# A change to a kernel

A Trainium2 kernel in raw Bass. Each change is traced through the code before it is run; then its result is given, and at the end why.

## The inputs

From the reference program:

~~~python
D_MODEL = 1024
BATCH = 1
SEQ = 512
DEPTH = 2
DEC_BATCH = 8
DEC_SEQ = 1
PAST_LEN = 1024
PAGE_SIZE = 128
F32 = jnp.float32
HEAD_DIM = 64
POOL_WINDOWS = (2, 4, 8, 16)
POOL_GROUPS = len(POOL_WINDOWS)
POOL_DIM = D_MODEL // 4
POOL_GROUP = POOL_DIM // POOL_GROUPS
POOL_BUF = max(POOL_WINDOWS) - 1
NSA_DIM = D_MODEL - POOL_DIM
NSA_HEADS = NSA_DIM // HEAD_DIM
NSA_KV_HEADS = 4
NSA_REP = NSA_HEADS // NSA_KV_HEADS
KV_DIM = NSA_KV_HEADS * HEAD_DIM
CMP_LEN = 32
CMP_STRIDE = 16
SLC_LEN = 64
SLC_TOP = 16
WINDOW = 512
QBLOCK = 128
IN_DIM_EVEN = POOL_DIM + NSA_DIM + 6 * KV_DIM + 3 * NSA_HEADS
RWKV_HEAD = 64
RWKV_HEADS = D_MODEL // RWKV_HEAD
DECAY_LORA = 64
AAA_LORA = 64
MV_LORA = 32
GATE_LORA = 128
LN_X_EPS = 64e-5
D_FF = 4 * D_MODEL
PLE_DIM = 256
RMS_EPS = 1e-6
N_EVEN = (DEPTH + 1) // 2
N_ODD = DEPTH // 2
NEG_INF = -1e30
SEL_BIG = 1e9
kernel_name = 'pool_nsa_rwkv7_hybrid_step'
~~~

The reference program's inputs, by name, type and shape:

~~~text
x_prompt: float32 [1, 512, 1024]
x_sample: float32 [8, 1, 1024]
cache_k: float32 [1, 80, 128, 2, 4, 64]
cache_v: float32 [1, 80, 128, 2, 4, 64]
page_table: int32 [8, 8]
state_win_k: float32 [1, 8, 512, 4, 64]
state_win_v: float32 [1, 8, 512, 4, 64]
state_pool: float32 [1, 8, 15, 256]
state_shift: float32 [1, 8, 1024]
state_wkv: float32 [1, 8, 16, 64, 64]
p_prompt: float32 [2, 1, 512, 256]
p_sample: float32 [2, 8, 1, 256]
norm_mix: float32 [2, 1024]
norm_mlp: float32 [2, 1024]
norm_ple: float32 [2, 1024]
mlp_w1: float32 [2, 1024, 4096]
mlp_w2: float32 [2, 4096, 1024]
ple_proj: float32 [2, 256, 1024]
ple_gate: float32 [2, 1024, 1024]
even_w_in: float32 [1, 1024, 2596]
even_w_out: float32 [1, 1024, 1024]
pool_w: float32 [1, 4, 64, 64]
pool_scale: float32 [1, 256]
q_gain: float32 [1, 64]
k_gain: float32 [1, 3, 64]
cmp_pe: float32 [1, 2, 32, 64]
cmp_w: float32 [1, 2, 32, 64, 64]
rwkv_mu: float32 [1, 6, 1024]
rwkv_wr: float32 [1, 1024, 1024]
rwkv_wk: float32 [1, 1024, 1024]
rwkv_wv: float32 [1, 1024, 1024]
rwkv_wo: float32 [1, 1024, 1024]
rwkv_w0: float32 [1, 1024]
rwkv_w1: float32 [1, 1024, 64]
rwkv_w2: float32 [1, 64, 1024]
rwkv_a0: float32 [1, 1024]
rwkv_a1: float32 [1, 1024, 64]
rwkv_a2: float32 [1, 64, 1024]
rwkv_v0: float32 [0, 1024]
rwkv_v1: float32 [0, 1024, 32]
rwkv_v2: float32 [0, 32, 1024]
rwkv_g1: float32 [1, 1024, 128]
rwkv_g2: float32 [1, 128, 1024]
rwkv_kk: float32 [1, 1024]
rwkv_ka: float32 [1, 1024]
rwkv_rk: float32 [1, 16, 64]
rwkv_lnw: float32 [1, 1024]
rwkv_lnb: float32 [1, 1024]
~~~

## The kernel

This version passes the check below. Parts that the changes do not touch are left out, as marked.

~~~python
import math
from contextlib import ExitStack
import numpy as np
import concourse.bass as bass
from concourse import mybir
F32 = mybir.dt.float32
F32R = mybir.dt.float32r
I32 = mybir.dt.int32
ALU = mybir.AluOpType
ACT = mybir.ActivationFunctionType
AX = mybir.AxisListType
D, SEQ, NS, PAST, PAGE = 1024, 512, 8, 1024, 128
# ... lines 13 to 19 left out
CL, CS = 32, 16
NC_P = SEQ // CS - 1
NC_S = PAST // CS - 1
# ... lines 23 to 27 left out
CH = 64
# ... lines 29 to 78 left out
    same = (np.arange(NS)[None, :] == s[:, None])
# ... lines 80 to 94 left out
    lv = []
# ... lines 96 to 98 left out
    lv = np.stack(lv, 1).astype(np.float32)
# ... lines 100 to 106 left out
def build(nc, a, o):
    with ExitStack() as top:
        sb = lambda ctx, name, shape, dt=F32: ctx.enter_context(nc.sbuf_tensor(name, shape, dt))
        layer0_sems = []
        in_layer0 = []
        def sem(name):
            if not in_layer0:
                return top.enter_context(nc.semaphore(name))
            layer0_sems.append(nc.alloc_semaphore(name=name))
            return layer0_sems[-1]
        P = top.enter_context(nc.psum_tensor("P", [128, 8, 512], F32))
# ... lines 118 to 239 left out
        def weight_head(act, u, units, ws):
# ... lines 241 to 245 left out
            act.activation(ws[:, u % 2, 0, :], ring[:, u % RING, :], ACT.Copy).then_inc(whead_ready, 1)
# ... lines 247 to 249 left out
        def first_head(act, u, i, ws):
            src, dst = first_quarter(u, i)
            if i == 0:
                act.wait_ge(weight_in[u % RING], 16 * (u // RING + 1))
            act.activation(ws[dst(0)], ring[src], ACT.Copy).then_inc(whead_part if i < 3 else whead_ready, 1)
        def first_rest(pool, u, i, part, ws):
            src, dst = first_quarter(u, i)
# ... lines 257 to 270 left out
        def split_head(act, src, dst):
            act.activation(dst, src, ACT.Copy).then_inc(xhead_ready, 1)
        def split_rest(dve, n, src, xh, dst):
            dve.wait_ge(xhead_ready, n + 1)
            dve.tensor_tensor(dst, src, xh.bitcast(F32), ALU.subtract).then_inc(xsplit_ready, 1)
# ... lines 276 to 278 left out
        def norm_act(act, i, e, dst, halves_of=None, units=None, ws=None):
            for k in range(KC):
                act.activation(dst[:, k, :], h[:, k, :], ACT.Square).then_inc(sq_ready, 1)
# ... lines 282 to 297 left out
        def norm_dve(dve, step, i, dst, col, halves_of=None, n=0):
# ... lines 299 to 310 left out
        def late_act(act, at, k, tile_no, col, hi):
            sq = full[:, 2, :] if k == 0 else full[:, 3 + k % 2, :]
            act.wait_ge(tile_free, tile_no + 1)
            if k >= 3:
                act.wait_ge(summed, KC * at + k - 2)
            act.activation(sq, h[:, k, :], ACT.Square).then_inc(squared, 1)
            act.activation(hi[:, k, :], h[:, k, :], ACT.Copy, scale=vec[:, col + k:col + k + 1]).then_inc(xhead_ready, 1)
        def late_dve(dve, at, k, x0, col, hi, lo):
# ... lines 319 to 322 left out
            if k == 0:
                dve.wait_ge(squared, KC * at + 1)
                dve.sem_inc(summed, 1)
            else:
                dve.wait_ge(squared, KC * at + k + 1)
                dve.wait_ge(summed, KC * at + k)
                dve.tensor_tensor(full[:, 2, :], full[:, 2, :], full[:, 3 + k % 2, :], ALU.add).then_inc(summed, 1)
        def late_pe(pe, at, bank):
            pe.wait_ge(summed, KC * (at + 1))
# ... lines 332 to 343 left out
        def tail(layer, u0):
            HC = FF // 128 // 2
            with ExitStack() as ctx:
# ... lines 347 to 458 left out
                def _(dve):
                    step = Chain(dve, dve_step, "dve")
                    def add_product_tile(t, m):
                        dve.wait_ge(tile_done, t + m + 1)
                        hv = halves(h[:, m, :])
                        dve.tensor_tensor(hv, hv, tile(t + m), ALU.add).then_inc(tile_free, 1)
# ... lines 465 to 510 left out
        def layer0():
            with ExitStack() as c0:
                xn = full
                Z = sb(c0, "Z", [128, 20, T])
# ... lines 515 to 519 left out
                KB = lambda b, gp: 8 + 2 * b + gp
# ... lines 521 to 559 left out
                with ExitStack() as c1:
# ... lines 561 to 572 left out
                    SS = spare[:, 0:NCOL]
# ... lines 574 to 581 left out
        def project_in(xn, Z, gates, cw, pe_, cmp_in):
            with ExitStack() as ctx:
# ... lines 584 to 610 left out
                with nc.Block(no_gpsimd_drain=True) as block:
# ... lines 612 to 615 left out
                    def _(sp):
# ... lines 617 to 623 left out
                        for dst, src in ((wgl, "wgl"), (to_rows, "to_rows"), (from_rows, "from_rows")):
                            sp.dma_start(dst, a[src]).then_inc(stage_in, 16)
# ... lines 626 to 655 left out
                    def _(act):
                        step = Chain(act, act_step, "act")
                        norm_act(act, i, e, xn, xs, units, ws)
                        for m in range(20):
                            act.wait_ge(tile_done, first + m + 1)
                            act.activation(halves(Z[:, m, :]), tile(first + m), ACT.Copy).then_inc(tile_free, 1)
# ... lines 662 to 690 left out
        def pool_and_values(mix, Z, Vt, Vn, pages, page_number, load_rows, raw, kwin, kv_stored, cw, pe_, KB,
                            QA, QZ, QG, cmp_in, peb_done, cmp_done, q_ready):
            with ExitStack() as ctx:
# ... lines 694 to 713 left out
                with nc.Block(no_gpsimd_drain=True) as block:
# ... lines 715 to 730 left out
                    def _(pe):
# ... lines 732 to 751 left out
                        for l in range(CL):
                            for kv in range(2):
                                src = Z[:, KB(kv, 0):KB(kv, 0) + 2, l:l + CS * (NC_P - 1) + 1:CS]
# ... lines 755 to 768 left out
                    def _(act):
                        for b in range(2):
                            for gp in range(2):
                                act.wait_ge(turned, 2 * b + gp + 1)
                                act.activation(Vt[:, b, :, gp * 128:(gp + 1) * 128],
                                               P[:, 2 * b + gp, :].rearrange("p (t d) -> p t d", t=NQ),
                                               ACT.Copy).then_inc(vcopied, 1)
                        act.wait_ge(turned, 5)
                        act.activation(Vn[:, :, :], P[0:NS, 4, :].rearrange("p (b d) -> p b d", b=2),
                                       ACT.Copy).then_inc(vcopied, 1)
                    @block.vector
                    def _(dve):
# ... lines 781 to 787 left out
                        src = ext
                        for gi, w in enumerate(W):
                            dst = (wa, wb)[gi % 2]
# ... lines 791 to 795 left out
                            src = dst
# ... lines 797 to 826 left out
        def compress_and_score(Z, gates, KCb, VCt, VCp, PcT, KB, cw, raw, kwin, QA, QZ, QG, SS, rows_in, peb_done,
                               cmp_done, q_ready, rows_taken, prompt_scores_of_pair, kv_stored, page_number, load_rows,
                               bias, dist, own_sample, small):
            with ExitStack() as ctx:
# ... lines 831 to 870 left out
                with nc.Block(no_gpsimd_drain=True) as block:
                    @block.sync
                    def _(sp):
# ... lines 874 to 879 left out
                        for s in range(2, NS):
# ... lines 881 to 884 left out
                            if s == 2:
                                sp.dma_start(bias, a["sbias"]).then_inc(stage_in, 16)
                                sp.dma_start(dist, a["dist"]).then_inc(stage_in, 16)
                                for dst, src in small:
                                    sp.dma_start(dst[:, :], a[src]).then_inc(stage_in, 16)
                    @block.tensor
                    def _(pe):
# ... lines 892 to 906 left out
                        def compress(s, half):
# ... lines 908 to 915 left out
                            for phase in range(CS // 2 * half, CS // 2 * half + CS // 2):
                                for l in (phase, phase + CS):
                                    for kv in range(2):
                                        src = lay[:, kv, phase, :, l // CS:l // CS + NC_S]
# ... lines 920 to 1034 left out
                    def _(act):
# ... lines 1036 to 1043 left out
                        def copy_values(s):
                            act.wait_ge(bank3_written, R_V[s])
                            act.activation(VCt[0:NC_S, s, :], P[0:NC_S, 3, 0:256], ACT.Copy).then_inc(bank3_read, 1)
# ... lines 1047 to 1058 left out
                        act.activation(VCp[:, :], P[:, 3, 0:256], ACT.Copy).then_inc(bank3_read, 1)
# ... lines 1060 to 1101 left out
                    def _(dve):
# ... lines 1103 to 1108 left out
                        def evict(s):
# ... lines 1110 to 1112 left out
                            for kv, dst in ((0, KCb), (1, VCb)):
                                dve.tensor_scalar(dst[:, s, :, 0:nc_],
                                                  P[:, 4 + 2 * kv + n % 2, 0:2 * nc_].rearrange("p (g c) -> p g c", g=2),
                                                  peb[:, kv:kv + 1], None, ALU.add).then_inc(cmp_free, 1)
# ... lines 1117 to 1205 left out
        def attention(mix, Z, gates, Vt, Vn, VCt, VCp, PcT, KB, pages, bias, dist, samegs, blockno, own_head, SS,
                      s_done, prompt_scores_of_pair):
            with ExitStack() as ctx:
# ... lines 1209 to 1214 left out
                S = sb(ctx, "S_", [128, SB, 4, 512])
# ... lines 1216 to 1235 left out
                with nc.Block(no_gpsimd_drain=True) as block:
# ... lines 1237 to 1346 left out
                    def _(act):
# ... lines 1348 to 1361 left out
                        def copies(v):
# ... lines 1363 to 1365 left out
                            for g2 in range(2):
                                act.wait_ge(t_done, 2 * v + g2 + 1)
                                act.activation(PT[:, v % 2, g2, 0:n], P[:, 4 + g2, 0:n], ACT.Copy).then_inc(t_copied, 1)
                        def copy_sample_rows(k):
                            act.wait_ge(pturned, k + 1)
                            if k < 3:
                                act.activation(SPT[:, 4 * k:4 * k + 4, :], P[:, 7, :].rearrange("p (i c) -> p i c", i=4),
                                               ACT.Copy).then_inc(spt_copied, 1)
                            else:
                                act.activation(SPT[0:NC_S, 12, :], P[0:NC_S, 7, 0:128], ACT.Copy)
                                act.activation(SPT[0:NS, 13:15, :], P[0:NS, 7, 128:384].rearrange("p (b c) -> p b c", b=2),
                                               ACT.Copy).then_inc(spt_copied, 1)
# ... lines 1378 to 1401 left out
                    def _(dve):
# ... lines 1403 to 1414 left out
                        def bias_and_maximum(w):
# ... lines 1416 to 1420 left out
                            for g2 in range(2):
                                slope = float(SLOPE[(2 * gp + g2) * REP + r])
                                dve.scalar_tensor_tensor(
                                    out=S[:, w % SB, 2 * g2:2 * g2 + 2, 0:n],
                                    in0=dist[:, 512 - n:512].unsqueeze(1).to_broadcast([128, 2, n]), scalar=slope,
                                    in1=P[:, 2 * g2:2 * g2 + 2, 0:n], op0=ALU.mult, op1=ALU.add)\
# ... lines 1427 to 1446 left out
                        def take_samples(e):
                            dve.wait_ge(pv_done, e + 1)
                            for g in range(GROUPS):
                                r = slice(32 * g, 32 * g + REP)
# ... lines 1451 to 1453 left out
                        def choose_blocks():
# ... lines 1455 to 1457 left out
                            step(dve.tensor_reduce(score, imp[:, 4:60].rearrange("p (b c) -> p b c", c=4), AX.X, ALU.add))
                            step(dve.tensor_tensor(score, score, imp[:, 3:56:4], ALU.add))
# ... lines 1460 to 1465 left out
                            step(dve.tensor_tensor(sel, sel, score.unsqueeze(2).to_broadcast([128, 14, 64]), ALU.add))
                        add = lambda c, n, ps: step(dve.tensor_tensor(SS[:, c:c + n], ps, bias[:, c:c + n], ALU.add))
# ... lines 1468 to 1470 left out
                        add(C_CMP, NC_S, fac[:, :])
                        maximum(0)
                        add(C_NSLC, NS, P[:, 5, 64:72])
                        add(C_NWIN, NS, P[:, 5, 72:80])
                        step(dve.tensor_tensor(gall[:, :, :], P[:, 7, 384:420].rearrange("p (h b) -> p h b", b=3),
                                               own_head[:, :].unsqueeze(2).to_broadcast([128, HEADS, 3]), ALU.mult))
                        step(dve.tensor_reduce(grow[:, :], gall[:, :, :].rearrange("p h b -> p b h"), AX.X, ALU.add))
# ... lines 1478 to 1507 left out
        def layer1():
            with ExitStack() as c0:
                R = full
                with ExitStack() as c1:
                    K, V, L, N_ = (sb(c1, n, [128, KC, T]) for n in ("K", "V", "L", "N_"))
# ... lines 1513 to 1516 left out
                    kk_root = sem("kk_root")
                    mix_and_project(R, K, V, L, N_, twa, tg, wa2, inv, kk_root)
                    A = sb(c1, "A", [128, KC, T])
                    with ExitStack() as c2:
# ... lines 1521 to 1527 stand in the diff
                        chunks(R, K, V, L, A, N_, twa, start)
                    sample_state(R, K, V, L, A, N_)
                    output(R, K, V, L, A, tg)
        def mix_and_project(R, K, V, xn, xx, twa, tg, wa2, inv, kk_root):
            with ExitStack() as ctx:
# ... lines 1533 to 1537 left out
                low = [Vf[:, at:at + KC * 256].rearrange("p (k c) -> p k c", k=KC) for at in (0, KC * T // 2)]
# ... lines 1539 to 1551 left out
                PROJ = ((2, K, R), (0, R, V), (3, V, V))
# ... lines 1553 to 1565 left out
                with nc.Block(no_gpsimd_drain=True) as block:
                    @block.sync
                    def _(sp):
                        for dst, src in ((low[0][:, :, 0:64], a["rwkv_w1"]), (low[0][:, :, 64:128], a["rwkv_a1"]),
# ... lines 1570 to 1572 left out
                            sp.dma_start(dst, src).then_inc(stage_in, 16)
# ... lines 1574 to 1620 left out
                    def _(act):
                        def heads(j):
                            src = PROJ[j][2]
                            for k in range(KC):
# ... lines 1625 to 1629 left out
                                split_head(act, src[:, k, :], xm[0][:, k, :])
                        def keys(m):
# ... lines 1632 to 1635 left out
                            act.activation(N_[:, m, :], K[:, m, :], ACT.Copy, scale=vec[:, c:c + 1]).then_inc(kk_ready, 1)
# ... lines 1637 to 1640 left out
                        for rows, dst, b, f in ((slice(0, 64), twa, 0, ACT.Tanh), (slice(64, 128), twa, 0, ACT.Copy),
                                                (slice(0, 128), tg, 2, ACT.Sigmoid)):
                            act.activation(halves(dst[rows, :]), P[rows, low_bank + b:low_bank + b + 2, 0:HT], f)\
                               .then_inc(low_free, 1)
                        for j, (_, dst, _) in enumerate(PROJ):
                            for u in range(4):
                                if u == 3 and j < 2:
                                    heads(j + 1)
                                for m in (2 * u, 2 * u + 1):
                                    act.wait_ge(tile_done, firsts[j] + m + 1)
                                    act.activation(halves(dst[:, m, :]), tile(firsts[j] + m), ACT.Copy)\
# ... lines 1652 to 1660 left out
                    def _(dve):
# ... lines 1662 to 1665 left out
                        def mix(j, k):
                            c = V_MU + KC * PROJ[j][0] + k
                            dve.wait_ge(xx_ready, k + 1)
                            dve.scalar_tensor_tensor(out=PROJ[j][2][:, k, :], in0=xx[:, k, :], scalar=vec[:, c:c + 1],
                                                     in1=xn[:, k, :], op0=ALU.mult, op1=ALU.add).then_inc(mixed, 1)
# ... lines 1671 to 1706 left out
        def rates(R, K, L, A, N_, twa, wa2, inv, kk_root, start):
            with ExitStack() as ctx:
# ... lines 1709 to 1733 left out
                with nc.Block(no_gpsimd_drain=True) as block:
                    @block.sync
                    def _(sp):
                        sp.dma_start(from_rows[:, :, :], a["from_rows"]).then_inc(rows_in_, 16)
                        sp.dma_start(start["restart"][:, :, :], a["restart"]).then_inc(stage_in, 16)
                        sp.dma_start(start["ident2"][:, :], a["ident2"]).then_inc(stage_in, 16)
                    @block.gpsimd
                    def _(pool):
                        pool.memset(start["S"][:, :, :], 0.0).then_inc(start["s_ready"], 1)
                        pool.memset(start["Y"][:, :, :, :, :], 0.0).then_inc(start["y_zero"], 1)
# ... lines 1744 to 1749 left out
                    def _(pe):
# ... lines 1751 to 1757 left out
                        def low_products(turn):
                            for x in turn:
                                bank_free(x)
                            for hf in range(2):
                                for x in turn:
                                    r = slice(0, 64) if x[0] == "w" else slice(64, 128)
# ... lines 1764 to 1782 left out
                    def _(act):
                        for x in low:
                            dst, col = (L, V_W0) if x[0] == "w" else (A, V_A0)
                            m = x[1]
                            act.wait_ge(lo_done, low_no[x])
                            act.activation(halves(dst[:, m, :]), P[:, bank(x):bank(x) + 2, 0:HT], ACT.Sigmoid,
# ... lines 1789 to 1793 left out
                    def _(dve):
# ... lines 1795 to 1799 left out
                        def key_scale(m):
# ... lines 1801 to 1803 left out
                            dve.tensor_scalar(s[:, m % 2, :], A[:, m, :], vec[:, V_KA + m:V_KA + m + 1],
                                              not_ka[:, m:m + 1], ALU.mult, ALU.add).then_inc(s_made, 1)
# ... lines 1806 to 1808 left out
                        dve.tensor_scalar(not_ka[:, :], vec[:, V_KA:V_KA + KC], -1.0, 1.0, ALU.mult, ALU.add)\
# ... lines 1810 to 1821 left out
        def decays(dve, step, c, L, start):
# ... lines 1823 to 1825 left out
            step(dve.tensor_scalar(Ls[:, :, 1:], L[:, :, c * CH:(c + 1) * CH], -math.exp(-0.5), None, ALU.mult))
            dve.tensor_tensor_scan(flat(Lc), flat(start["restart"][:, :, :]), flat(Ls), 0.0, ALU.mult, ALU.add)\
               .then_inc(start["ls_ready"], 1)
        def chunks(R, K, V, L, A, N_, twa, start):
            with ExitStack() as ctx:
                tri = twa[:, 0:128]
                level = twa[:, 128:512].rearrange("p (l t) -> p l t", l=6)
                ident2, E, Y, S = (start[n] for n in ("ident2", "E", "Y", "S"))
# ... lines 1834 to 1836 left out
                AR = sb(ctx, "AR", [128, 2, KC, 2, CH])
                BK = sb(ctx, "BK", [128, 2, KC, CH])
                G = sb(ctx, "G", [128, 2, 2, KC, 2, CH])
                assert U_WO % RING == RING - 1
                spare = ring[:, 0:RING - 1, :].rearrange("p r c -> p (r c)")
# ... lines 1842 to 1851 stand in the diff
                         "tu_ready uf_ready xl_ready x_done x_ready sa_done sa_ready o_done s_done o_read")
                ls_ready, ep_done, em_done, s_ready, y_zero = \
                    (start[n] for n in ("ls_ready", "ep_done", "em_done", "s_ready", "y_zero"))
                (til_ready, g_done, g_ready, tm_done, tm_ready, y_done, y_ready, tu_done,
                 tu_ready, uf_ready, xl_ready, x_done, x_ready, sa_done, sa_ready, o_done, s_done, o_read) = \
                    (sem("w_" + n) for n in names.split())
                state["stage"] += 32
                landed = state["stage"]
# ... lines 1860 to 1865 stand in the diff
                tu_no = lambda c, lv, hf: 2 * (c * (LEV + 1) + lv) + hf + 1
                with nc.Block(no_gpsimd_drain=True) as block:
                    @block.sync
                    def _(sp):
                        for dst, src in ((tri, "tri"), (level, "level")):
                            sp.dma_start(dst, a[src]).then_inc(stage_in, 16)
# ... lines 1872 to 1876 left out
                    def _(pe):
                        def scores(c, q):
# ... lines 1879 to 1883 left out
                            for n in range(4):
                                for p, r in half_rows:
# ... lines 1886 to 1890 left out
                        def turn(c, j):
                            pe.wait_ge(g_ready, 4 * c + j + 1)
                            for n in range(KC):
                                for p, r in half_rows:
                                    x = V[r, n, c * CH:(c + 1) * CH] if j == 0 else BK[r, j - 1, n, :]
                                    mm = pe.matmul(P[r, G_BANK[j], n * CH:(n + 1) * CH], x, ident2[r, :],
                                                   start=True, stop=True)
                            mm.then_inc(tm_done, 1)
                        def times_t(c, lv):
                            pe.wait_ge(xl_ready, c * (LEV + 1) + lv + 1)
# ... lines 1901 to 1925 stand in the diff
                            pe.wait_ge(s_ready, c + 1)
                            pe.wait_ge(g_ready, 4 * c + 4)
                            pe.wait_ge(tm_ready, 3 * c + 3)
                            if c:
                                pe.wait_ge(o_read, c)
                            for n in range(KC):
                                at = slice(n * CH, (n + 1) * CH)
                                for p, r in half_rows:
                                    pe.matmul(P[r, 4, at], AR[r, c % 2, n, 0, :], S[r, n, :], start=True, stop=False)
                                for p, r in half_rows:
                                    mm = pe.matmul(P[r, 4, at], G[r, c % 2, 1, n, 0, :], tm[r, c % 2, 0, n, :],
                                                   start=False, stop=True)
# ... lines 1938 to 1944 stand in the diff
                                    mm = pe.matmul(P[r, 5, n * CH:(n + 1) * CH], Uf[r, n, :], X[r, n, :],
                                                   start=True, stop=True)
                            mm.then_inc(sa_done, 1)
                        def o_part(c, hf):
                            pe.wait_ge(sa_ready, c + 1)
                            for n in range(4 * hf, 4 * hf + 4):
                                at = slice(n * CH, (n + 1) * CH)
                                for p, r in half_rows:
                                    pe.matmul(P[r, 4, at], S[r, n, :], AR[r, c % 2, n, 1, :], start=True, stop=False)
                                for p, r in half_rows:
                                    pe.matmul(P[r, 4, at], SA[r, n, :], G[r, c % 2, 0, n, 1, :],
                                              start=False, stop=False)
                                for p, r in half_rows:
                                    mm = pe.matmul(P[r, 4, at], tm[r, c % 2, 0, n, :], G[r, c % 2, 1, n, 1, :],
# ... lines 1959 to 1961 left out
                        def s_part(c):
                            for n in range(KC):
                                at = slice(n * CH, (n + 1) * CH)
                                for p, r in half_rows:
                                    pe.matmul(P[r, 5, at], tm[r, c % 2, 1, n, :], SA[r, n, :], start=True, stop=False)
                                for p, r in half_rows:
                                    mm = pe.matmul(P[r, 5, at], tm[r, c % 2, 2, n, :], tm[r, c % 2, 0, n, :],
# ... lines 1969 to 1974 left out
                        for c in range(NCH + 1):
                            before, after = c > 0, c + 1 < NCH
                            for lv in range(LEV + 1):
# ... lines 1978 to 2002 left out
                        for n in range(KC):
                            for p, r in half_rows:
                                mm = pe.matmul(P[r, 4, n * CH:(n + 1) * CH], S[r, n, :], ident2[r, :],
# ... lines 2006 to 2008 left out
                    def _(act):
# ... lines 2010 to 2014 left out
                        def copies(c):
                            if c >= 2:
                                act.wait_ge(o_done, c - 1)
                                act.wait_ge(s_done, c - 1)
                            for j in range(3):
                                act.wait_ge(tm_done, 3 * c + j + 1)
                                act.activation(tm[:, c % 2, j, :, :], by_n(G_BANK[j]), ACT.Copy).then_inc(tm_ready, 1)
# ... lines 2022 to 2029 stand in the diff
                        def sac(c):
                            act.wait_ge(sa_done, c + 1)
                            act.activation(SA[:, :, :], by_n(5), ACT.Copy).then_inc(sa_ready, 1)
                        def oc(c):
                            act.wait_ge(o_done, c + 1)
                            act.activation(L[:, :, c * CH:(c + 1) * CH], by_n(4), ACT.Copy).then_inc(o_read, 1)
                        exps(1)
                        copies(0)
                        for c in range(NCH + 1):
                            for lv in range(LEV + 1):
# ... lines 2040 to 2044 left out
                                    (xc, sac, oc)[lv](c - 1)
                            if c + 1 < NCH:
                                copies(c + 1)
                            if c + 2 < NCH:
                                exps(c + 2)
                        xc(NCH)
# ... lines 2051 to 2056 stand in the diff
                                e = c * (LEV + 1) + lv
                                if e >= 2:
                                    pool.wait_ge(tu_ready, 2 * (e - 1))
                                pool.tensor_tensor(XL[:, e % 2, :, :], G[:, c % 2, 0, :, 0, :],
                                                   level[:, lv, :].unsqueeze(1).to_broadcast([128, KC, CH]),
                                                   ALU.mult).then_inc(xl_ready, 1)
# ... lines 2063 to 2071 stand in the diff
                        def tilde_sources(c):
                            t = slice(c * CH, (c + 1) * CH)
                            dve.wait_ge(em_done, c + 1)
                            if c:
                                dve.wait_ge(tm_done, 3 * c)
                            dve.tensor_tensor(BK[:, 0, :, :], A[:, :, t], Em[:, :, 1:], ALU.mult)
                            step(dve.tensor_tensor(BK[:, 1, :, :], K[:, :, t], Em[:, :, 1:], ALU.mult))
                        def tilde_targets(c):
                            t = slice(c * CH, (c + 1) * CH)
# ... lines 2081 to 2083 left out
                            dve.tensor_copy(Eend[:, c % 3, :], Ep[:, :, CH])
                            dve.scalar_tensor_tensor(out=AR[:, c % 2, :, 0, :], in0=N_[:, :, t], scalar=-1.0,
                                                     in1=Ep[:, :, 0:CH], op0=ALU.mult, op1=ALU.mult)
                            step(dve.tensor_tensor(AR[:, c % 2, :, 1, :], R[:, :, t], Ep[:, :, 1:], ALU.mult))
                            dve.sem_inc(til_ready, 1)
                        def mask(c, q):
                            dve.wait_ge(g_done, 4 * c + q + 1)
                            n = slice(q % 2 * 4, q % 2 * 4 + 4)
                            dve.tensor_tensor(G[:, c % 2, q // 2, n, :, :].rearrange("p n a t -> p n (a t)"),
                                              P[:, G_BANK[q], :].rearrange("p (n t) -> p n t", n=4),
                                              tri[:, :].unsqueeze(1).to_broadcast([128, 4, 128]), ALU.mult)\
                               .then_inc(g_ready, 1)
                        def tu_first(c):
# ... lines 2097 to 2129 stand in the diff
                            step(dve.tensor_tensor(S[:, :, :], S[:, :, :],
                                                   P[:, 5, :].rearrange("p (n t) -> p n t", n=KC), ALU.add))
# ... lines 2132 to 2137 stand in the diff
                        dve.wait_ge(stage_in, landed)
                        for q in range(4):
                            mask(0, q)
                        for c in range(NCH + 1):
                            before, after = c > 0, c + 1 < NCH
                            for lv in range(LEV + 1):
# ... lines 2144 to 2156 left out
        def sample_state(R, K, V, L, A, N_):
            with ExitStack() as ctx:
                ident2 = sb(ctx, "ident3", [128, 64])
                S = sb(ctx, "Ss", [128, NS, KC, HD])
# ... lines 2161 to 2172 left out
                with nc.Block(no_gpsimd_drain=True) as block:
                    @block.sync
                    def _(sp):
                        sp.dma_start(ident2[:, :], a["ident2"]).then_inc(stage_in, 16)
# ... lines 2177 to 2196 left out
                    def _(pool):
                        pool.wait_ge(stage_in, landed)
                        pool.wait_ge(dec_ready, 1)
                        for v, x in enumerate((N_, L, A, K, R)):
                            for s in range(NS):
                                if v:
                                    pool.wait_ge(spread, NS * (v - 1) + s + 1)
                                pool.tensor_tensor(dg[:, s, :, :],
                                                   ident2[:, :].unsqueeze(1).to_broadcast([128, KC, HD]),
                                                   x[:, :, SEQ + s:SEQ + s + 1].to_broadcast([128, KC, HD]),
                                                   ALU.mult).then_inc(dg_ready, 1)
                    @block.vector
                    def _(dve):
# ... lines 2210 to 2212 left out
                        for v in range(VECS):
                            for s in range(NS):
                                dve.wait_ge(spread, NS * v + s + 1)
                                x, y = S[:, s, :, :], tmp[:, s, :, :]
                                if v == 0:
                                    step(dve.tensor_tensor(y, x, ps(s), ALU.mult))
                                    mm = dve.tensor_reduce(sa[:, s, :], y, AX.X, ALU.add, negate=True)
                                elif v == 1:
                                    mm = dve.tensor_tensor(x, x, ps(s), ALU.mult)
                                elif v < 4:
                                    by = sa[:, s, :] if v == 2 else V[:, :, SEQ + s]
                                    step(dve.tensor_tensor(y, ps(s), by.unsqueeze(2).to_broadcast([128, KC, HD]),
                                                           ALU.mult))
                                    mm = dve.tensor_tensor(x, x, y, ALU.add)
                                else:
                                    step(dve.tensor_tensor(y, x, ps(s), ALU.mult))
                                    mm = dve.tensor_reduce(sa[:, s, :], y, AX.X, ALU.add)
# ... lines 2230 to 2234 left out
        def output(R, K, V, O, B, tg):
            with ExitStack() as ctx:
# ... lines 2237 to 2255 left out
                with nc.Block(no_gpsimd_drain=True) as block:
# ... lines 2257 to 2260 left out
                    def _(pool):
                        step = Chain(pool, rk_step, "rk")
                        for m in range(KC):
# ... lines 2264 to 2267 left out
                            pool.tensor_tensor(x, x, vec[:, V_RK + m:V_RK + m + 1].to_broadcast([128, T]), ALU.mult)\
# ... lines 2269 to 2315 left out
                    def _(dve):
# ... lines 2317 to 2319 left out
                        def centre(m):
                            x = O[:, m, :]
                            dve.wait_ge(mean_done, m + 1)
                            dve.scalar_tensor_tensor(out=halves(x), in0=sums(0), scalar=-1.0 / HD, in1=halves(x),
                                                     op0=ALU.mult, op1=ALU.add).then_inc(centred, 1)
# ... lines 2325 to 2397 left out
    two = lambda v: np.concatenate([v, v])[:, None]
# ... lines 2399 to 2465 left out
~~~

## The check

Each version is built for the chip and then run in the instruction-level simulator with its race detector on. The run must end, and the outputs must be finite and agree with the reference within bounds. A version can fail by a data race, a semaphore race, a deadlock, NaN or inf, wrong values, a read of memory that it has not written, or a refusal by the build. The simulator fills memory that was never written with NaN and refuses most reads of bytes that still belong to an earlier tile. The race detector takes semaphore waits and drains, with what follows from them, as order. Queue order serves between TensorE's matmuls and transposes, except in the row-tile case below; on another engine it does not order a compute instruction's write after an earlier compute instruction's read, whatever the distance. It also counts as data races, when nothing orders them, two engines on one PSUM bank and 32-partition quadrant, reads included; two matmuls from different row tiles of one tiling mode into one bank and quadrant; and two Pool instructions in which different Q7 cores both read or both write the same 16 partitions, the cores being counted from each operand's start partition. A wait on an engine's compute instruction covers its earlier compute instructions. Most reads of SBUF or PSUM bytes last written under another tensor's name are refused, padding included.

## Change 1, to the kernel above

~~~diff
--- before.py
+++ after.py
@@ -1521,7 +1521,7 @@
                         start = {"ident2": sb(c2, "ident2", [128, 64]),
                                  "restart": sb(c2, "restart", [128, KC, CH + 1]),
                                  "E": sb(c2, "E", [128, 2, KC, CH + 1]),
-                                 "Y": sb(c2, "Y", [128, 5, 2, 4, CH]),
+                                 "Y": sb(c2, "Y", [128, 5, 2, 4, CH // 2]),
                                  "S": sb(c2, "S1", [128, KC, CH])}
                         start.update((n, sem("w_" + n)) for n in ("ls_ready", "ep_done", "em_done", "s_ready", "y_zero"))
                         rates(R, K, L, A, N_, twa, wa2, inv, kk_root, start)
@@ -1842,10 +1842,14 @@
                 tm = spare[:, 0:3072].rearrange("p (d j n t) -> p d j n t", d=2, j=3, n=KC)
                 XL = spare[:, 3072:4096].rearrange("p (d n t) -> p d n t", d=2, n=KC)
                 Uf = spare[:, 4096:4608].rearrange("p (n t) -> p n t", n=KC)
-                TUP = 512 + 32
+                TUP = 256 + 32
                 TU = spare[:, 4608:4608 + 2 * TUP].rearrange("p (h c) -> p h c", h=2)
-                Tm = lambda hf: TU[:, hf, 0:256].rearrange("p (n t) -> p n t", n=4)
-                Um = lambda hf: TU[:, hf, 256:512].rearrange("p (n t) -> p n t", n=4)
+                Tm = lambda hf: TU[:, hf, 0:128].rearrange("p (n t) -> p n t", n=4)
+                Um = lambda hf: TU[:, hf, 128:256].rearrange("p (n t) -> p n t", n=4)
+                ident32 = sb(ctx, "ident32", [128, 32])
+                in_block = sb(ctx, "in_block", [128, 2])
+                blocks_known = sem("w_blocks_known")
+                ident_ready = sem("w_ident_ready")
                 X = rstd[:, 0:512].rearrange("p (n t) -> p n t", n=KC)
                 SA = sb(ctx, "SA", [128, KC, CH])
                 names = ("til_ready g_done g_ready tm_done tm_ready y_done y_ready tu_done "
@@ -1860,6 +1864,8 @@
                 state["stores"] += 16
                 LEV = 5
                 half_rows = [(p, slice(64 * p, 64 * p + 64)) for p in range(2)]
+                quarter = lambda p, b: slice(64 * p + 32 * b, 64 * p + 32 * b + 32)
+                quarter_rows = [(b, quarter(p, b)) for p in range(2) for b in range(2)]
                 blocks = lambda x, lv, odd: x.rearrange("p (m two w) -> p m two w", two=2, w=1 << lv)[:, :, odd, :]
                 compact = lambda x, lv: x.rearrange("p (m w) -> p m w", w=1 << lv)
                 y_no = lambda c, lv, hf: 2 * (c * LEV + lv - 1) + hf + 1
@@ -1901,25 +1907,40 @@
                             for hf in range(2):
                                 if c or lv:
                                     pe.wait_ge(tu_ready, tu_no(c, lv, hf) - 2)
+                                else:
+                                    pe.wait_ge(ident_ready, 1)
                                 for n in range(4):
-                                    for p, r in half_rows:
-                                        t = blocks(Tm(hf)[r, n, :] if lv else ident2[r, :], lv, 0)
-                                        mm = pe.matmul(compact(P[r, hf, n * 32:n * 32 + 32], lv),
-                                                       XL[r, (c * (LEV + 1) + lv) % 2, 4 * hf + n, :], t,
+                                    x = lambda r, b: XL[r, (c * (LEV + 1) + lv) % 2, 4 * hf + n, 32 * b:32 * b + 32]
+                                    if lv == LEV:
+                                        for p in range(2):
+                                            mm = pe.matmul(P[quarter(p, 1), hf, n * 32:n * 32 + 32],
+                                                           x(quarter(p, 0), 1), Tm(hf)[quarter(p, 0), n, :],
+                                                           start=True, stop=True)
+                                        continue
+                                    for b, r in quarter_rows:
+                                        t = blocks(Tm(hf)[r, n, :] if lv else ident32[r, :], lv, 0)
+                                        mm = pe.matmul(compact(P[r, hf, n * 16:n * 16 + 16], lv), x(r, b), t,
                                                        start=True, stop=True)
                                 mm.then_inc(y_done, 1)
                         def t_times(c, lv):
                             for hf in range(2):
                                 pe.wait_ge(y_ready, y_no(c, lv, hf))
+                                if lv == LEV:
+                                    for n in range(4):
+                                        for p in range(2):
+                                            r = quarter(p, 1)
+                                            mm = pe.matmul(P[quarter(p, 0), hf, 256 + 32 * n:288 + 32 * n],
+                                                           Y[r, lv - 1, hf, n, :], Um(hf)[r, n, :],
+                                                           start=True, stop=True)
+                                    mm.then_inc(tu_done, 1)
+                                    continue
                                 for which in range(2):
-                                    if which == 0 and lv == LEV:
-                                        continue
                                     for n in range(4):
-                                        for p, r in half_rows:
+                                        for b, r in quarter_rows:
                                             u, y = Um(hf)[r, n, :], Y[r, lv - 1, hf, n, :]
                                             w, x = (u, blocks(y, lv, 0)) if which == 0 else (y, blocks(u, lv, 1))
-                                            at = 128 + 128 * which + 32 * n
-                                            mm = pe.matmul(compact(P[r, hf, at:at + 32], lv), w, x,
+                                            at = 128 + 64 * which + 16 * n
+                                            mm = pe.matmul(compact(P[r, hf, at:at + 16], lv), w, x,
                                                            start=True, stop=True)
                                 mm.then_inc(tu_done, 1)
                         def x_part(c):
@@ -1938,7 +1959,7 @@
                             mm.then_inc(x_done, 1)
                         def sa_part(c):
                             pe.wait_ge(tu_ready, tu_no(c, LEV, 1))
-                            pe.wait_ge(uf_ready, c + 1)
+                            pe.wait_ge(uf_ready, 2 * c + 2)
                             pe.wait_ge(x_ready, c + 1)
                             for n in range(KC):
                                 for p, r in half_rows:
@@ -2022,8 +2043,10 @@
                         def y_copy(c, lv):
                             for hf in range(2):
                                 act.wait_ge(y_done, tu_no(c, lv, hf))
-                                act.activation(blocks(Y[:, lv - 1, hf, :, :].rearrange("p n t -> p (n t)"), lv, 0),
-                                               compact(P[:, hf, 0:128], lv), ACT.Copy).then_inc(y_ready, 1)
+                                y = Y[:, lv - 1, hf, :, :].rearrange("p n t -> p (n t)")
+                                dst, src = (y, P[:, hf, 0:128]) if lv == LEV \
+                                    else (blocks(y, lv, 0), compact(P[:, hf, 0:64], lv))
+                                act.activation(dst, src, ACT.Copy).then_inc(y_ready, 1)
                         def xc(c):
                             act.wait_ge(x_done, c + 1)
                             act.activation(X[:, :, :], by_n(4), ACT.Copy).then_inc(x_ready, 1)
@@ -2051,6 +2074,11 @@
                     @block.gpsimd
                     def _(pool):
                         pool.wait_ge(stage_in, landed)
+                        pool.tensor_copy(in_block[:, 0:1], level[:, LEV, 32:33]).then_inc(blocks_known, 1)
+                        pool.wait_ge(blocks_known, 1)
+                        pool.tensor_scalar(in_block[:, 1:2], in_block[:, 0:1], -1.0, 1.0, ALU.mult, ALU.add)\
+                            .then_inc(blocks_known, 1)
+                        pool.wait_ge(blocks_known, 2)
                         for c in range(NCH):
                             pool.wait_ge(g_ready, 4 * c + 2)
                             for lv in range(LEV + 1):
@@ -2063,9 +2091,10 @@
                             pool.wait_ge(tu_ready, tu_no(c, LEV - 1, 1))
                             if c:
                                 pool.wait_ge(sa_done, c)
-                            pool.tensor_copy(Uf[:, :, 0:32].rearrange("p (h n) t -> p h n t", h=2),
-                                             TU[:, :, 256:512].rearrange("p h (n t) -> p h n t", n=4)[:, :, :, 0:32])\
-                                .then_inc(uf_ready, 1)
+                            for b in range(2):
+                                pool.tensor_scalar(Uf[:, :, 32 * b:32 * b + 32].rearrange("p (h n) t -> p h n t", h=2),
+                                                   TU[:, :, 128:256].rearrange("p h (n t) -> p h n t", n=4),
+                                                   in_block[:, b:b + 1], None, ALU.mult).then_inc(uf_ready, 1)
                     @block.vector
                     def _(dve):
                         step = Chain(dve, dve_step, "dve")
@@ -2097,33 +2126,38 @@
                             e = c * (LEV + 1)
                             dve.wait_ge(xl_ready, e + 1)
                             if c:
-                                dve.wait_ge(uf_ready, c)
+                                dve.wait_ge(uf_ready, 2 * c)
                                 dve.wait_ge(tu_ready, 2 * e)
+                            by4 = lambda x, n: x.unsqueeze(1).to_broadcast([128, 4, n])
                             for hf in range(2):
-                                dve.tensor_tensor(Um(hf), XL[:, e % 2, 4 * hf:4 * hf + 4, :],
-                                                  ident2[:, :].unsqueeze(1).to_broadcast([128, 4, CH]), ALU.add)
-                                dve.tensor_copy(Tm(hf)[:, :, 1::2],
-                                                ident2[:, 1::2].unsqueeze(1).to_broadcast([128, 4, 32]))
+                                x = XL[:, e % 2, 4 * hf:4 * hf + 4, :]
+                                u = dve.tensor_tensor(Um(hf), x[:, :, 0:32], x[:, :, 32:64], ALU.add)
+                                dve.tensor_copy(Tm(hf)[:, :, 1::2], by4(ident32[:, 1::2], 16))
+                            step(u)
+                            for hf in range(2):
+                                dve.tensor_tensor(Um(hf), Um(hf), by4(ident32[:, :], 32), ALU.add)
                             for hf in range(2):
                                 dve.wait_ge(y_done, tu_no(c, 0, hf))
                                 dve.tensor_tensor(Tm(hf)[:, :, 0::2],
-                                                  P[:, hf, 0:128].rearrange("p (n t) -> p n t", n=4),
-                                                  ident2[:, 0::2].unsqueeze(1).to_broadcast([128, 4, 32]), ALU.add)\
-                                   .then_inc(tu_ready, 1)
+                                                  P[:, hf, 0:64].rearrange("p (n t) -> p n t", n=4),
+                                                  by4(ident32[:, 0::2], 16), ALU.add).then_inc(tu_ready, 1)
                         def tu(c, lv):
                             w = 1 << lv
                             for hf in range(2):
                                 dve.wait_ge(tu_done, y_no(c, lv, hf))
                                 dve.wait_ge(tu_ready, tu_no(c, lv - 1, hf))
                                 if lv < LEV:
-                                    x = TU[:, hf, 0:512 + 2 * w].rearrange("p (q c) -> p q c", q=2)[:, :, 0:256]
+                                    x = TU[:, hf, 0:256 + 2 * w].rearrange("p (q c) -> p q c", q=2)[:, :, 0:128]
                                     x = x.rearrange("p q (m two w) -> p q m two w", two=2, w=w)[:, :, :, 0, :]
-                                    dve.tensor_tensor(x, x, P[:, hf, 128:384].rearrange(
+                                    dve.tensor_tensor(x, x, P[:, hf, 128:256].rearrange(
                                         "p (q m w) -> p q m w", q=2, w=w), ALU.add).then_inc(tu_ready, 1)
                                 else:
-                                    dve.tensor_tensor(Uf[:, 4 * hf:4 * hf + 4, 32:64], Um(hf)[:, :, 32:64],
-                                                      P[:, hf, 256:384].rearrange("p (n t) -> p n t", n=4),
-                                                      ALU.add).then_inc(tu_ready, 1)
+                                    dve.wait_ge(uf_ready, 2 * c + 2)
+                                    for p in range(2):
+                                        r = quarter(p, 0)
+                                        u = dve.tensor_copy(Uf[r, 4 * hf:4 * hf + 4, 32:64],
+                                                            P[r, hf, 256:384].rearrange("p (n t) -> p n t", n=4))
+                                    u.then_inc(tu_ready, 1)
                         def new_state(c):
                             dve.wait_ge(s_done, c + 1)
                             dve.wait_ge(o_done, c + 1)
@@ -2132,6 +2166,8 @@
                             dve.tensor_tensor(S[:, :, :], S[:, :, :],
                                               Eend[:, c % 3, :].unsqueeze(2).to_broadcast([128, KC, CH]), ALU.mult)\
                                .then_inc(s_ready, 1)
+                        dve.tensor_tensor(ident32[:, :], ident2[:, 0:32], ident2[:, 32:64], ALU.add)\
+                           .then_inc(ident_ready, 1)
                         tilde_sources(0)
                         tilde_targets(0)
                         decays(dve, step, 1, L, start)
~~~

### Trace

1. Hunks in order.
- Y shrinks to [128,5,2,4,32].
- TUP becomes 288. Tm is at 0:128 and Um at 128:256. New: ident32, in_block, blocks_known, ident_ready.
- New helpers: quarter and quarter_rows.
- times_t and t_times become 32-row matmuls in banks hf = 0, 1, with a cross-quadrant form at lv 5.
- sa_part waits uf_ready 2c+2.
- y_copy copies 64 columns, or 128 at lv 5.
- Pool builds in_block.
- Pool writes Uf with two tensor_scalar calls.
- DVE changes tu_first and tu, and makes ident32.

2. Layout of TU. At lv 4, w = 16. `TU[:, hf, 0:256 + 2 * w]` has 288 columns, split as q=2, c=144. For q=0 the even blocks are T columns 0:16, 32:48 and so on. For q=1 the start is 144, so the blocks are U columns 16:32 of each n, the last being 240:256. The view ends at 288 = TUP, and no padding is selected. At lv 1 the size is 260, c=130, and U starts at 130, the odd block. PSUM 128:256 gives 64 elements per q, and 4·32/2 = 64 match.

3. Values at lv 0. XL rows (p,0) are nonzero only in columns 0:32 and rows (p,1) only in 32:64, so `x[:, :, 0:32]` plus `x[:, :, 32:64]` is the compact diagonal block. ident32 adds both halves of ident2, giving an identity in each quadrant. The matmul takes XL columns 32b:32b+32 on rows quarter(p,b), with 16 even columns of ident32, into `n*16:n*16+16`. Four n fill 0:64, which DVE reads. Shapes agree.

4. Middle level, lv 2. Y is scattered to even blocks of 128 columns: 16 blocks of 4, and the compact source has 16 blocks of 4. The odd blocks must be zero. The memset of the whole smaller Y in rates covers them. t_times puts T products at 128:192 and U products at 192:256, the order the q split needs.

5. Level 5. The times_t operand is XL rows (p,0), columns 32:64, with T00, giving X^T T00 on quadrant (p,1), columns 0:128. y_copy moves all 128 columns into Y[4]. t_times takes Y and Um on rows (p,1) into quadrant (p,0) at 256:384, which is T00^T X U11, the wanted upper right block. Does y_copy read unwritten PSUM at rows (p,0), columns 64:128? P is one tensor for the whole kernel, and pool_and_values reads whole banks 0 to 3 on 128 partitions, written by then. The bytes are old products under the same name, and Y rows (p,0) of level 5 have no reader.

6. Can different row tiles meet in one bank and quadrant? Below lv 5 each row tile writes its own quadrant. At lv 5 row tile 64p writes quadrant (p,1), last written by row tile 64p+32 in t_times(c,4). times_t waits tu_ready at tu_no(c,5,hf)-2, which is tu(c,4) for that hf, and DVE waited tu_done first. t_times(c,5) waits y_ready behind y_done. For c+1, lv 0, the wait is on tu(c,5,hf), again behind tu_done. For example c=0: tu_no(1,0,0)-2 = 11, the lv 5, hf 0 increment. Every tile switch has a completed chain. The Trainium skill's TensorE page permits tile positions 0/32/64/96 matched to operand start partitions, so the operands at 96 are legal.

7. Engine against engine in banks 0 and 1. ACT reads bank hf after y_done, and PE returns to that bank only after y_ready. DVE reads after tu_done, and PE returns after tu_ready. hf 0 and 1 are separate banks. The G_BANK list is left out, and the diff does not move it.

8. ident32. Is ident2 read before its DMA has landed, now that the read precedes `dve.wait_ge(stage_in, landed)`? The same early part calls decays, which reads start["restart"]. Both restart and ident2 raise stage_in in rates. A sound wait for restart must be for the sum of the two, so it covers ident2. The rates wait itself is left out. PE waits ident_ready 1 at c=0, lv=0, so hf 0 and 1 both follow. DVE's own readers come in tu_first, behind the step in tilde_sources(0), whose wait covers the earlier ident32 write.

9. tu_first ordering. The queue holds u0, copy0, u1, copy1. step(u) waits on u1, which covers u0, so the in-place additions read finished sums. The increments on tu_ready follow the additions and the odd-column copies. Old Um readers are PE t_times(c-1,5), covered by tu_ready 2e, and Pool, covered by uf_ready 2c. For c=1 that is 2, both Pool writes of chunk 0. XL slot e%2 is rewritten only after tu_ready 2(e-1), so the reads of x are over.

10. Pool setup. stage_in is waited before level is read. The copy raises blocks_known to 1, it is waited, the second raises it to 2, and that is waited. Level 5 selects source rows below 32 for targets from 32, so column 32 is 1 on rows (p,0) and 0 on (p,1), and the second column is its complement. The mask definition is left out, but the masked G and the lv 5 block agree with it. No PSUM operand; tensor_scalar takes a [128,1] pointer, with three free dims as the copy had.

11. Uf. Pool b=0 writes columns 0:32 as U00 or zero, b=1 writes 32:64 as zero or U11, after tu_ready of lv 4 (hf 1) and sa_done c. DVE then waits uf_ready 2c+2 and overwrites rows (p,0), columns 32:64. The second copy raises tu_ready; a wait on it covers the first. sa_part waits both tu_ready and uf_ready 2c+2. All 64×64 entries are defined.

12. Is there a cycle from the new DVE wait? For chunk c it needs Pool, which needs sa_done c, meaning sa_part(c-1). That part needs tu(c-1,5), uf_ready 2c and x_ready c, all from finished chunk c-1 work and the early levels of iteration c, which `(xc, sac, oc)[lv](c - 1)` also shows on ACT. At c=0 there is no sa_done wait. No cycle appears.

13. Space: Y frees 5,120 bytes per partition, the additions take 136, and TU shrinks. Two semaphores are added; the running total cannot be formed from the code.

14. No fault was found. The riskiest access is the lv 5 cross-quadrant matmul into a bank and quadrant used by another row tile, closed by `pe.wait_ge(tu_ready, tu_no(c, lv, hf) - 2)` behind DVE's tu_done wait. Remaining doubt lies in the left-out stage_in wait and the semaphore total. The forecast is a pass.

Verdict before the run: it passes the check (chance of passing: 85 in 100).

### Result

The version passed the check. It also gave the right result on a Trainium2 chip.

## Why change 1 passed

A near version failed with a data race:

~~~text
RaceCondition: Serialization hazard (Pool instruction with Q7 core 0 writing SBUF partitions 32-47 then Pool instruction with Q7 core 2 writing SBUF partitions 32-47): the earlier instruction is Pool instruction #165 and engine Pool is only synchronized with Pool instructions through #164 when the current instruction issues; two Q7 cores both reading, or both writing, the same 16 SBUF partitions at the same time can corrupt data and hang the Pool engine (seen on trn2 hardware). Make the Pool engine wait for the earlier instruction's completion before it issues the current one.
Earlier instruction:
[cut]
~~~

From that version to this one (the hunks that bear on the fault; 2 others are left out):

~~~diff
--- before.py
+++ after.py
@@ -1848,4 +1848,6 @@
                 Um = lambda hf: TU[:, hf, 128:256].rearrange("p (n t) -> p n t", n=4)
                 ident32 = sb(ctx, "ident32", [128, 32])
+                in_block = sb(ctx, "in_block", [128, 2])
+                blocks_known = sem("w_blocks_known")
                 ident_ready = sem("w_ident_ready")
                 X = rstd[:, 0:512].rearrange("p (n t) -> p n t", n=KC)
@@ -2072,7 +2074,10 @@
                     @block.gpsimd
                     def _(pool):
-                        for p in range(2):
-                            pool.memset(Uf[quarter(p, 1), :, 0:32], 0.0)
                         pool.wait_ge(stage_in, landed)
+                        pool.tensor_copy(in_block[:, 0:1], level[:, LEV, 32:33]).then_inc(blocks_known, 1)
+                        pool.wait_ge(blocks_known, 1)
+                        pool.tensor_scalar(in_block[:, 1:2], in_block[:, 0:1], -1.0, 1.0, ALU.mult, ALU.add)\
+                            .then_inc(blocks_known, 1)
+                        pool.wait_ge(blocks_known, 2)
                         for c in range(NCH):
                             pool.wait_ge(g_ready, 4 * c + 2)
@@ -2087,8 +2092,8 @@
                             if c:
                                 pool.wait_ge(sa_done, c)
-                            for b, r in quarter_rows:
-                                pool.tensor_copy(Uf[r, :, 32 * b:32 * b + 32].rearrange("p (h n) t -> p h n t", h=2),
-                                                 TU[r, :, 128:256].rearrange("p h (n t) -> p h n t", n=4))\
-                                    .then_inc(uf_ready, 1)
+                            for b in range(2):
+                                pool.tensor_scalar(Uf[:, :, 32 * b:32 * b + 32].rearrange("p (h n) t -> p h n t", h=2),
+                                                   TU[:, :, 128:256].rearrange("p h (n t) -> p h n t", n=4),
+                                                   in_block[:, b:b + 1], None, ALU.mult).then_inc(uf_ready, 1)
                     @block.vector
                     def _(dve):
@@ -2148,4 +2153,5 @@
                                         "p (q m w) -> p q m w", q=2, w=w), ALU.add).then_inc(tu_ready, 1)
                                 else:
+                                    dve.wait_ge(uf_ready, 2 * c + 2)
                                     for p in range(2):
                                         r = quarter(p, 0)
~~~

The easiest place to break was Pool's write of `Uf`, which must put different columns on alternate 32-partition blocks. The rule, from the message and the check, is that Q7 cores are counted from an operand's start partition, and two cores may not write the same 16 partitions without a wait between the instructions.

The near version used `pool.memset(Uf[quarter(p, 1), :, 0:32], 0.0)` and `pool.tensor_copy(Uf[r, ...])`. An operand starting at partition 32 has core 0 on 32-47, while the `XL` product, starting at 0, has core 2 there. The message names exactly those cores and partitions. The earlier instruction is likely the memset with p=0 and the later one the first `XL` product, whose `g_ready` wait covers no Pool work. The start-32 copy before the next chunk's `XL` is another candidate.

Here `in_block[:, b:b + 1]` selects the rows, so `Uf[:, :, 32 * b:32 * b + 32]` and `TU[:, :, 128:256]` start at partition 0. The setup and `XL` operands do too, so each core keeps its own 16 partitions. Both `blocks_known` waits order the mask's making. DVE then overwrites its quarter only after `dve.wait_ge(uf_ready, 2 * c + 2)`.

The trace in hindsight. The forecast was right. Recounted: `tu_no(1,0,0) - 2` is 13 - 2 = 11, Y frees 5,120 bytes, and the additions take 128 + 8 = 136.

Steps 10 and 11 reach the deciding lines and check values, waits and coverage of `Uf`, but do not count Q7 cores from the start partitions, so the near version's hazard was not closed explicitly. Step 6 closes the row-tile risk well.

Step 7 omits level 0, where DVE reads bank hf after `y_done`, not `tu_done`, and PE returns after `tu_ready`; the order still holds. It also rests on the left-out `G_BANK`, step 8 on the left-out wait in rates, and step 10 on the left-out mask definition. The pass settles the doubts on `stage_in` and the semaphore total for this version.

To carry over. When a change gives Pool work on selected 32-partition blocks, count the Q7 cores from each operand's start partition and compare them with neighbouring Pool instructions that start elsewhere, asking which wait separates them.
